# A change to a kernel

A Trainium2 kernel in Tile for eight cores. Each change is traced through the code before it is run; then its result is given, and at the end why.

## The inputs

From the reference program:

~~~python
D_MODEL = 1024
BATCH = 1
SEQ = 4096
DEPTH = 1
D_MIX = D_MODEL
D_POOL = D_MIX // 2
D_MLSTM = D_MIX - D_POOL
POOL_WINDOWS = (2, 4, 8, 16)
N_POOL_GROUPS = len(POOL_WINDOWS)
POOL_GROUP_DIM = D_POOL // N_POOL_GROUPS
N_HEADS = 4
HEAD_DIM = D_MLSTM // N_HEADS
CONV_WIDTH = 4
CHUNK = 128
EPS = 1e-6
OFF_U = 0
OFF_ZP = OFF_U + D_POOL
OFF_Q = OFF_ZP + D_POOL
OFF_K = OFF_Q + D_MLSTM
OFF_V = OFF_K + D_MLSTM
OFF_O = OFF_V + D_MLSTM
OFF_ZM = OFF_O + D_MLSTM
OFF_G = OFF_ZM + D_MLSTM
D_IN_PROJ = OFF_G + 2 * N_HEADS
kernel_name = "hymba_pool_mlstm_adaln_block"
_drawn_inputs = setup_float32
def setup_float32(seed: int = 0) -> dict:
    key = jax.random.key(0)
    ks = jax.random.split(key, 16)
    nrm = jax.random.normal
    f32 = jnp.float32
    x = nrm(ks[0], (BATCH, SEQ, D_MODEL), f32)
    c = nrm(ks[1], (BATCH, D_MODEL), f32)
    norm_g = 1.0 + 0.02 * nrm(ks[2], (DEPTH, D_MODEL), f32)
    w_ada = 0.5 * D_MODEL ** -0.5 * nrm(ks[3], (DEPTH, D_MODEL, 3 * D_MODEL), f32)
    b_ada = 0.01 * nrm(ks[4], (DEPTH, 3 * D_MODEL), f32)
    w_in = D_MODEL ** -0.5 * nrm(ks[5], (DEPTH, D_MODEL, D_IN_PROJ), f32)
    b_igate = 0.1 * nrm(ks[6], (DEPTH, N_HEADS), f32)
    b_fgate = jnp.linspace(3.0, 6.0, N_HEADS, dtype=f32)[None, :] + 0.1 * nrm(ks[7], (DEPTH, N_HEADS), f32)
    b_gates = jnp.concatenate([b_igate, b_fgate], axis=-1)
    conv_w = 0.5 * nrm(ks[8], (DEPTH, CONV_WIDTH, 2 * D_MLSTM), f32)
    conv_b = 0.02 * nrm(ks[9], (DEPTH, 2 * D_MLSTM), f32)
    w_pool = POOL_GROUP_DIM ** -0.5 * nrm(ks[10], (DEPTH, N_POOL_GROUPS, POOL_GROUP_DIM, POOL_GROUP_DIM), f32)
    ls_pool = 1.0 + 0.1 * nrm(ks[11], (DEPTH, D_POOL), f32)
    mh_norm_g = 1.0 + 0.02 * nrm(ks[12], (DEPTH, D_MLSTM), f32)
    w_out = D_MIX ** -0.5 * nrm(ks[13], (DEPTH, D_MIX, D_MODEL), f32)
    final_g = 1.0 + 0.02 * nrm(ks[14], (D_MODEL,), f32)
    return {"x": x, "c": c, "norm_g": norm_g, "w_ada": w_ada, "b_ada": b_ada,
            "w_in": w_in, "b_gates": b_gates, "conv_w": conv_w, "conv_b": conv_b,
            "w_pool": w_pool, "ls_pool": ls_pool, "mh_norm_g": mh_norm_g,
            "w_out": w_out, "final_g": final_g}
def setup_float32(seed=0):
    import zlib
    import numpy as np
    out = dict(_drawn_inputs(seed))
    spreads = {}
    factors = {'norm_g': 8.0,
     'b_ada': 8.0,
     'conv_b': 64.0,
     'ls_pool': 3.945,
     'mh_norm_g': 64.0,
     'final_g': 8.827,
     'conv_w': 3.968}
    for name, (base, spread) in spreads.items():
        noise = np.random.default_rng([zlib.crc32(name.encode()), seed]).standard_normal(out[name].shape)
        drawn = base * np.exp(spread * noise) if base else spread * noise
        out[name] = __import__('jax').numpy.asarray(drawn.astype(out[name].dtype))
    for name, factor in factors.items():
        out[name] = (out[name] * factor).astype(out[name].dtype)
    return out
def setup_inputs():
    return {k: jnp.asarray(v).astype(jnp.bfloat16) for k, v in setup_float32(0).items()}
~~~

## The kernel

This version passes the check below. Parts that the changes do not touch are left out, as marked.

~~~python
import numpy as np
import ml_dtypes
import concourse.bass as bass
from concourse import mybir
from concourse.replica_groups import get_cc_xor_peer_info
F32 = mybir.dt.float32
BF = mybir.dt.bfloat16
AF = mybir.ActivationFunctionType
ALU = mybir.AluOpType
GROUPS = [list(range(8))]
D = 1024
NT = 256
HALO = 16
NH = NT + HALO
EPS = 1e-6
KAPPA = 1.0 / float(np.sqrt(128.0))
OFF = {"u": 0, "zp": 512, "q": 1024, "k": 1536, "v": 2048, "o": 2560, "zm": 3072, "g": 3584}
C_FLAG, C_INV, C_OA, C_OB, C_N = 0, 1, 65, 81, 97
def input_shard_spec():
    ax = ("core_a", "core_b", "hbm")
    return {"w_ada": (None, None, ax), "b_ada": (None, ax)}
def _core_table():
    t = np.zeros((8, 128, C_N), np.float32)
    for r in range(8):
        t[r, :, C_FLAG] = 0.0 if r == 0 else 1.0
        for g in range(4):
            w = 2 ** (g + 1)
            pos = np.arange(1, 17) if r == 0 else np.full(16, 100)
            t[r, :, C_INV + 16 * g:C_INV + 16 * (g + 1)] = 1.0 / np.minimum(pos, w)
        t[r, :, C_OA + r] = 1.0
        t[r, :, C_OB + 8 + r] = 1.0
    return t
def kernel(tc, ins, outs):
    nc = tc.nc
    from contextlib import ExitStack
    with ExitStack() as st:
        cst = st.enter_context(tc.tile_pool(name="cst", bufs=1))
        wk = st.enter_context(tc.tile_pool(name="wk", bufs=2))
        psum = st.enter_context(tc.tile_pool(name="ps", bufs=1, space=bass.MemoryType.PSUM))
        _body(tc, nc, ins, outs, cst, wk, psum, st)
def _body(tc, nc, ins, outs, cst, wk, psum, st):
    setup_cm = tc.tile_pool(name='setup', bufs=1)
    stp = setup_cm.__enter__()
    pid = nc.sync.partition_id()
    x, out = ins["x"], outs[0]
    identb_d = nc.inline_tensor(np.eye(128, dtype=ml_dtypes.bfloat16), name="identb")
    identf_d = nc.inline_tensor(np.eye(128, dtype=np.float32), name="identf")
# ... lines 48 to 67 left out
    def after(inst, prev, sync=True):
        cls = mybir.DependencyClass.Sync if sync else mybir.DependencyClass.NoSync
        tc.add_manual_dep(inst.ins, prev.ins.name, mybir.DependencyInfo(cls, mybir.DependencyReason.DATA), reason="order")
        return inst
    ssx = stp.tile([128, 5], F32, name="ssx")
    nc.vector.memset(ssx[:], 1.0)
    epst = cst.tile([128, 2], F32, name="epst")
    nc.vector.memset(epst[:], EPS)
    mhalf = cst.tile([128, 8], F32, name="mhalf")
    nc.gpsimd.memset(mhalf[:], -0.5)
    prm_r = stp.tile([64, 128], BF, name="prm_r")
    nc.sync.dma_start(out=prm_r[0:8, :], in_=ins["c"][0, :].rearrange("(k p) -> k p", p=128))
    identb = cst.tile([128, 128], BF, name="identb_s")
    nc.scalar.dma_start(out=identb[:], in_=identb_d[:])
    wada = stp.tile([128, 8, 384], BF, name="wada")
    nc.sync.dma_start(out=wada[:], in_=ins["w_ada"][0].rearrange("(k p) c -> p k c", p=128))
    bada = stp.tile([1, 384], BF, name="bada")
    nc.scalar.dma_start(out=bada[:], in_=ins["b_ada"][:, :])
    xt = cst.tile([128, 4, D], BF, name="xt")
    xh = stp.tile([32, D], BF, name="xh")
# ... lines 88 to 98 left out
    ct = cst.tile([128, C_N], F32, name="ct")
    nc.sync.dma_start(out=ct[:], in_=ct_d[bass.ds(pid, 1), :, :].rearrange("o p c -> p (o c)"))
    identf = stp.tile([128, 128], F32, name="identf_s")
    nc.sync.dma_start(out=identf[:], in_=identf_d[:])
    bg = stp.tile([36, 1], BF, name="bg")
# ... lines 104 to 106 left out
    wgr = stp.tile([128, 8, 8], BF, name="w_gr")
    nc.sync.dma_start(out=wgr[:], in_=wv[:, :, OFF["g"]:OFF["g"] + 8])
    wg = stp.tile([128, 8, 64], BF, name="w_g")
    nc.vector.memset(wg[:], 0.0)
    g3 = cst.tile([96, 2, NT], BF, name="g3")
    nc.vector.memset(g3[:], 0.0)
    mn3 = stp.tile([96, 32], BF, name="mn3")
    nc.vector.memset(mn3[:], 0.0)
    rows = stp.tile([36, 2, NT], F32, name="rows")
    nc.vector.memset(rows[:], 0.0)
    lneps = cst.tile([128, 1], F32, name="lneps")
    nc.vector.memset(lneps[:], float(np.log(EPS)))
    ones = stp.tile([4, NT], F32, name="ones")
    nc.vector.memset(ones[:], 1.0)
    def ps_pj(shape, dt=F32):
        return psum.tile(shape, dt, name="pj", tag="pj", bufs=3)
    def ps_tr(shape, dt=BF):
        return psum.tile(shape, dt, name="tr", tag="tr", bufs=1)
    def ps_sd(shape, dt=F32):
        return psum.tile(shape, dt, name="sd", tag="sd", bufs=2)
    def ps_nm(shape, dt=F32):
        return psum.tile(shape, dt, name="nm", tag="nm", bufs=2)
    mm = nc.tensor.matmul
    junk = stp.tile([128, D], BF, name="junk")
    junkd = stp.tile([128, D], BF, name="junkd")
    def square_dve(c):
        nc.vector.scalar_tensor_tensor(out=junkd[:], in0=xt[:, c, :], scalar=1.0, in1=xt[:, c, :], op0=ALU.mult, op1=ALU.mult,
                                       accum_out=ssx[:, c:c + 1])
# ... lines 135 to 137 left out
    with tc.high_priority():
        pt = ps_tr([128, 64])
        nc.tensor.transpose(pt[:, 0:8], prm_r[0:8, :], identb[0:8, 0:8])
        ccol = stp.tile([128, 8], F32, name="ccol")
        nc.vector.tensor_copy(ccol[:], pt[:, 0:8])
        scb = stp.tile([128, 8], BF, name="scb")
# ... lines 144 to 147 left out
        modrow = stp.tile([1, 384], F32, name="modrow")
        modrow_i = nc.vector.tensor_add(modrow[:], mps[:], bada[:])
        modall = stp.tile([8, 384], F32, name="modall")
        with tc.collective(replica_groups=GROUPS, shared_outs=[modall[:]], sems=1) as cc:
            inc = cc.remote_dma_broadcast_einops(modall[:], modrow[:], remote_sem=cc.sems[0],
                                                 repeat="R p c -> S (R p) c")
            cc.wait_inc(cc.sems[0], inc, acquire=[modall[:]])
            mod_trigger = cc.last_trigger
    pieces = []
    win = {}
    def wload(dst, src):
        i = nc.sync.dma_start(out=dst, in_=src)
        after(i, pieces[-2] if len(pieces) >= 2 else mod_trigger)
        pieces.append(i)
    wpool = cst.tile([128, 4, 128], BF, name="wpool")
    gsel_s = stp.tile([8, 3, 128], BF, name="gsel_s")
    fgb = cst.tile([128, D], BF, name="fgb")
    selneg = cst.tile([128, 4, 128], BF, name="selneg_s")
    self_s = stp.tile([4, 4, 128], F32, name="self_s")
    cmask = cst.tile([128, 128], BF, name="cmask_s")
    wmask = stp.tile([128, 2, 128], BF, name="wmask_s")
    for nm in ("k", "v", "q", "u", "zp", "zm", "o"):
        win[nm] = cst.tile([128, 8, 512], BF, name=f"w_{nm}", tag=f"w_{nm}")
# ... lines 171 to 179 left out
    wo = cst.tile([128, 8, D], BF, name="wo")
# ... lines 181 to 183 left out
    rsx = cst.tile([128, 5], F32, name="rsx")
    xn = stp.tile([128, 4, D], BF, name="xn")
    prm = cst.tile([128, 64], F32, name="prm")
    modc = cst.tile([128, 8, 3], F32, name="modc")
    mcf = modc[:].rearrange("p r j -> p (r j)")
    s1 = cst.tile([128, 8], F32, name="s1")
    hM = cst.tile([128, 8, 2 * NH], BF, name="hM")
    hMp = hM[:].rearrange("p k (a c) -> p k a c", a=2)
    hh = stp.tile([128, 8, 2, HALO], F32, name="hh")
    after(nc.scalar.activation(epst[:, 1:2], epst[:, 1:2], AF.Sqrt), silu_c, sync=False)
    def xnorm(c):
        n = 32 if c == 4 else 128
        src = xh[:] if c == 4 else xt[:, c, :]
        if c in (0, 4, 2):
            nc.scalar.activation(junk[0:n, :], src, AF.Square, accum_out=ssx[0:n, c:c + 1])
        elif c == 3:
            square_dve(3)
        nc.scalar.activation(rsx[0:n, c:c + 1], ssx[0:n, c:c + 1], AF.Sqrt, scale=1.0 / D, bias=epst[0:n, 0:1])
        nc.vector.reciprocal(rsx[0:n, c:c + 1], rsx[0:n, c:c + 1])
        nc.vector.tensor_scalar(out=xh[:] if c == 4 else xn[:, c, :], in0=src, scalar1=rsx[0:n, c:c + 1], scalar2=None, op0=ALU.mult)
    tph = ps_tr([128, 8, 32])
    xps = [ps_pj([128, 4, NT], BF), ps_pj([128, 4, NT], BF), ps_pj([128, 4, NT], BF), ps_sd([128, 4, NT], BF)]
    def xpose(c):
        p, i = c // 2, c % 2
        for k in range(8):
            nc.tensor.transpose(xps[2 * p + k // 4][:, k % 4, i * 128:(i + 1) * 128], xn[:, c, k * 128:(k + 1) * 128], identb[:])
    def modulate(p):
        for k in range(8):
            src = xps[2 * p + k // 4][:, k % 4, :]
            if k in (2, 4, 7):
                nc.scalar.activation(hMp[:, k, p, HALO:NH], src, AF.Identity, scale=s1[:, k:k + 1], bias=mcf[:, k:k + 1])
            else:
                nc.vector.tensor_scalar(out=hMp[:, k, p, HALO:NH], in0=src, scalar1=s1[:, k:k + 1], scalar2=mcf[:, k:k + 1],
                                        op0=ALU.mult, op1=ALU.add)
# ... lines 218 to 247 left out
    bgf = stp.tile([36, 1], F32, name="bgf")
    nc.gpsimd.tensor_copy(bgf[0:4, :], bg[0:4, :])
    nc.gpsimd.tensor_scalar(out=bgf[32:36, :], in0=bg[32:36, :], scalar1=-1.0, scalar2=None, op0=ALU.mult)
    sc = cst.tile([128, 8], F32, name="sc")
    nc.gpsimd.tensor_copy(sc[:, 0:4], prm[:, 24:28])
    nc.gpsimd.tensor_scalar(out=sc[:, 4:8], in0=prm[:, 28:32], scalar1=0.5, scalar2=None, op0=ALU.mult)
    last_mm = [None]
    def proj_ch(nm, b, p, lo=0):
        ps = ps_pj([128, NH])
        for k in range(8):
            last_mm[0] = mm(ps[:, lo:NH], win[nm][:, k, b * 128:(b + 1) * 128], hMp[:, k, p, lo:NH], start=(k == 0), stop=(k == 7))
        return ps
    def proj_tok(nm, tt, p):
        ps = ps_pj([128, 512])
        for k in range(8):
            last_mm[0] = mm(ps[:], hMp[:, k, p, HALO + tt * 128:HALO + (tt + 1) * 128], win[nm][:, k, :], start=(k == 0), stop=(k == 7))
        return ps
    def silu_done(i):
        if exp_gate[0] is not None:
            after(i, exp_gate[0], sync=False)
        last_silu[0] = i
    def conv_silu(ps, cb, dst, dve=False):
        acc = wk.tile([128, NT], F32, name="cacc", tag="cacc", bufs=6)
        if dve:
            nc.vector.tensor_scalar(out=acc[:], in0=ps[:, HALO:NH], scalar1=prm[:, 56 + cb:57 + cb], scalar2=prm[:, 16 + cb:17 + cb],
                                    op0=ALU.mult, op1=ALU.add)
        else:
            nc.scalar.activation(acc[:], ps[:, HALO:NH], AF.Identity, scale=prm[:, 32 + 24 + cb:33 + 24 + cb], bias=prm[:, 16 + cb:17 + cb])
        for j in (2, 1, 0):
            nc.vector.scalar_tensor_tensor(out=acc[:], in0=ps[:, HALO - 3 + j:NH - 3 + j], scalar=prm[:, 32 + 8 * j + cb:33 + 8 * j + cb],
                                           in1=acc[:], op0=ALU.mult, op1=ALU.add)
        i = nc.scalar.activation(dst, acc[:], AF.Silu)
        silu_done(i)
    last_silu = [None]
    exp_gate = [None]
    S = [dict() for _ in range(2)]
    gateb = [None]
    late = None
    def POOL(p):
        return cst if p == 0 else late
    def init(p):
        s = S[p]
        s["kT"] = POOL(p).tile([128, 4, NT], BF, name=f"kT{p}")
        s["qT"] = POOL(p).tile([128, 4, NT], BF, name=f"qT{p}")
        s["v1"] = POOL(p).tile([128, 2, 4, 130], BF, name=f"v1{p}")
        nc.gpsimd.memset(s["v1"][:, :, :, 128:130], 1.0)
        s["mixT"] = POOL(p).tile([128, 8, NT], BF, name=f"mixT{p}")
        s["og"] = POOL(p).tile([128, 2, 512], BF, name=f"og{p}")
        s["P"] = POOL(p).tile([128, 4, 384], BF, name=f"P{p}")
        s["cin"] = POOL(p).tile([128, 4, 129], BF, name=f"cin{p}")
        s["sl"] = cst.tile([128, 4, 129], BF, name=f"sl{p}")
        s["qt"] = s["qT"]
        s["yo"] = []
    def K(p, b):
        conv_silu(proj_ch("k", b, p, HALO - 4), 4 + b, S[p]["kT"][:, b, :], dve=(p == 1))
    def Q(p, b):
        conv_silu(proj_ch("q", b, p, HALO - 4), b, S[p]["qT"][:, b, :])
    def V(p, tt):
        ps = proj_tok("v", tt, p)
        dst, src = S[p]["v1"][:, tt, :, 0:128], ps[:].rearrange("p (h v) -> p h v", h=4)
        if p == 0:
            nc.scalar.copy(dst, src)
        else:
            nc.vector.tensor_copy(dst, src)
    def U(p, g):
        pu = proj_ch("u", g, p)
        u = wk.tile([128, NH], F32, name="u", tag="u", bufs=2)
        nc.scalar.copy(u[:], pu[:, 0:NH])
        cur, lo = u, 0
        for lev in range(g + 1):
            sh = 1 << lev
            nxt = wk.tile([128, NH], F32, name="ul", tag="ul", bufs=3)
            nlo = lo + sh
            S[p]["last_u"] = nc.gpsimd.tensor_tensor(out=nxt[:, nlo:NH], in0=cur[:, nlo:NH], in1=cur[:, nlo - sh:NH - sh], op=ALU.add)
            cur, lo = nxt, nlo
        pl = wk.tile([128, NT], BF, name="pl", tag="pl", bufs=4)
        iw = 1.0 / (2 << g)
        nc.vector.scalar_tensor_tensor(out=pl[:], in0=cur[:, HALO:NH], scalar=iw, in1=u[:, HALO:NH], op0=ALU.mult, op1=ALU.subtract)
        if p == 0:
            t16 = wk.tile([128, 16], F32, name="t16")
            nc.vector.tensor_mul(t16[:], cur[:, HALO:HALO + 16], ct[:, C_INV + 16 * g:C_INV + 16 * (g + 1)])
            nc.vector.tensor_sub(pl[:, 0:16], t16[:], u[:, HALO:HALO + 16])
        S[p][f"pl{g}"] = pl
    def ZP(p, g):
        pz = proj_ch("zp", g, p, HALO)
        zs = wk.tile([128, NT], BF, name="zs", tag="zs", bufs=4)
        silu_done(nc.scalar.activation(zs[:], pz[:, HALO:NH], AF.Silu))
        S[p][f"zs{g}"] = zs
    def PB(p, g):
        py = ps_sd([128, NT])
        mm(py[:], wpool[:, g, :], S[p][f"pl{g}"][:], start=True, stop=True)
        nc.vector.scalar_tensor_tensor(out=S[p]["mixT"][:, g, :], in0=py[:], scalar=sc[:, g:g + 1], in1=S[p][f"zs{g}"][:],
                                       op0=ALU.mult, op1=ALU.mult)
    def Z(p, tt):
        pz = proj_tok("zm", tt, p)
        t1 = wk.tile([128, 512], BF, name="ot1", tag="ot1", bufs=2)
        silu_done(nc.scalar.activation(t1[:], pz[:], AF.Silu))
        S[p][f"t1{tt}"] = t1
    def O(p, tt):
        po = proj_tok("o", tt, p)
        th2 = wk.tile([128, 512], BF, name="oth", tag="oth", bufs=2)
        silu_done(nc.scalar.activation(th2[:], po[:], AF.Tanh, scale=0.5))
        nc.vector.scalar_tensor_tensor(out=S[p]["og"][:, tt, :], in0=th2[:], scalar=1.0, in1=S[p][f"t1{tt}"][:], op0=ALU.add, op1=ALU.mult)
    def fold():
        for k in range(8):
            for n in range(2):
                sl = slice(n * 512, (n + 1) * 512)
                f = nc.gpsimd.tensor_tensor(out=wo[:, k, sl], in0=wo[:, k, sl], in1=gateb[0][:, sl], op=ALU.mult)
                if k == 0 and n == 0:
                    after(f, S[0]["last_u"], sync=False)
    def a2a(dst, src):
        with tc.collective(replica_groups=GROUPS, shared_outs=[dst[:]], sems=1) as cc:
            inc = cc.remote_dma_broadcast_einops(dst[:].rearrange("p h v -> p (h v)"), src[:].rearrange("p h v -> p (h v)"),
                                                 remote_sem=cc.sems[0], rearrange="R (S p) c -> S (R p) c", sizes={"S": 8})
            cc.wait_inc(cc.sems[0], inc, acquire=[dst[:]])
            return cc.last_trigger
    def ST(p):
        s = S[p]
        vw = cst.tile([128, 2, 4, 130], BF, name="vw")
        for tt in range(2):
            for h in range(4):
                nc.vector.tensor_scalar(out=vw[:, tt, h, :], in0=s["v1"][:, tt, h, :],
                                        scalar1=wse[:, 2 * p + tt, h:h + 1], scalar2=None, op0=ALU.mult)
        kt = wk.tile([128, 2, 4, 128], BF, name="ktok", tag="ktok", bufs=1)
        for tt in range(2):
            tp = ps_tr([128, 4, 128])
            for h in range(4):
                nc.tensor.transpose(tp[:, h, :], s["kT"][:, h, tt * 128:(tt + 1) * 128], identb[:])
            nc.vector.tensor_copy(kt[:, tt], tp[:])
        cs = cst.tile([128, 4, 129], BF, name="cs")
        for hp in range(2):
            ps = ps_nm([128, 2, 129])
            for hh_ in range(2):
                h = 2 * hp + hh_
                for tt in range(2):
                    mm(ps[:, hh_, :], kt[:, tt, h, :], vw[:, tt, h, 0:129], start=(tt == 0), stop=(tt == 1))
            nc.vector.tensor_copy(cs[:, 2 * hp:2 * hp + 2, :], ps[:])
        with tc.high_priority():
            a2a(s["sl"], cs)
    def CB(p):
        s = S[p]
        cc_ = cst.tile([128, 4, 129], BF, name="ccomb")
        terms = [(WC[0], S[0]["sl"])] if p == 0 else [(WC[1], S[0]["sl"]), (WC[2], s["sl"])]
        for hp in range(2):
            ps = ps_nm([128, 2, 129])
            for hh_ in range(2):
                h = 2 * hp + hh_
                for n, (W, sl) in enumerate(terms):
                    mm(ps[:, hh_, :], W[:, h, :], sl[:, h, :], start=(n == 0), stop=(n == len(terms) - 1))
            nc.vector.tensor_copy(cc_[:, 2 * hp:2 * hp + 2, :], ps[:])
        with tc.high_priority():
            s["trig"] = a2a(s["cin"], cc_)
    def DEC(p, h):
        dp = ps_sd([128, 3, 128])
        mm(dp[:, 0:2, :], selneg[0:96, h, :], g3[:, p, :].rearrange("k (a c) -> k a c", a=2), start=True, stop=False)
        mm(dp[:, 2, :], selneg[0:96, h, :], g3[:, p, 128:256], start=False, stop=False)
        mm(dp[:, 0:3:2, :], identb[:], cmask[:].unsqueeze(1).to_broadcast([128, 2, 128]), start=False, stop=True)
        E = S[p]["P"][:, h, :]
        after(nc.scalar.activation(E[:, 0:256], dp[:, 0:2, :].rearrange("p a c -> p (a c)"), AF.Exp, bias=cols[:, 2 * p, h:h + 1]),
              pre_exp, sync=False)
        exp_gate[0] = nc.scalar.activation(E[:, 256:384], dp[:, 2, :], AF.Exp, bias=cols[:, 2 * p + 1, h:h + 1])
    def SC(p, h):
        s = S[p]
        bq = ps_sd([128, NT])
        mm(bq[:], selneg[0:4, h, :], er[:, p, :], start=True, stop=True)
        sp = ps_sd([128, 384])
        mm(sp[:, 0:256], s["kT"][:, h, 0:128], s["qT"][:, h, :], start=True, stop=True)
        mm(sp[:, 256:384], s["kT"][:, h, 128:256], s["qT"][:, h, 128:256], start=True, stop=True)
        nc.vector.scalar_tensor_tensor(out=s["P"][:, h, :], in0=sp[:], scalar=KAPPA, in1=s["P"][:, h, :], op0=ALU.mult, op1=ALU.mult)
        nc.vector.scalar_tensor_tensor(out=s["qt"][:, h, :], in0=s["qT"][:, h, :], scalar=-KAPPA, in1=bq[:], op0=ALU.mult, op1=ALU.mult)
    def NM(p, tt):
        s = S[p]
        mp = wk.tile([128, 4, 128], BF, name="mp", tag="mp", bufs=2)
        ssq = wk.tile([128, 4], F32, name="ssq")
        dd = wk.tile([128, 4], F32, name="dd")
        nps = []
        for hp in range(2):
            ps = ps_nm([128, 2, 129]) if tt == 0 else ps_sd([128, 2, 129])
            nps.append(ps)
            for hh_ in range(2):
                h = 2 * hp + hh_
                blk = [(0, tt * 128)] if tt == 0 else [(0, 128), (1, 256)]
                for n, (sb, c0) in enumerate(blk):
                    mm(ps[:, hh_, :], s["P"][:, h, c0:c0 + 128], s["v1"][:, sb, h, 0:129], start=(n == 0), stop=False)
                mm(ps[:, hh_, :], s["qt"][:, h, tt * 128:(tt + 1) * 128], s["cin"][:, h, :], start=False, stop=True)
        for hp in range(2):
            for hh_ in range(2):
                h = 2 * hp + hh_
                jk = wk.tile([128, 128], BF, name="jk")
                nc.scalar.activation(jk[:], nps[hp][:, hh_, 0:128], AF.Square, accum_out=ssq[:, h:h + 1])
            nc.scalar.activation(dd[:, 2 * hp:2 * hp + 2], nps[hp][:, :, 128], AF.Square, scale=EPS ** 0.5)
        nc.vector.tensor_max(dd[:], dd[:], e3[:, 2 * p + tt, :])
        nc.vector.scalar_tensor_tensor(out=ssq[:], in0=ssq[:], scalar=1.0 / 128, in1=dd[:], op0=ALU.mult, op1=ALU.add)
        rs = wk.tile([128, 4], F32, name="rs")
        nc.vector.tensor_scalar(out=ssq[:], in0=ssq[:], scalar1=1e-36, scalar2=None, op0=ALU.add)
        nc.gpsimd.tensor_tensor(out=rs[:], in0=ssq[:], in1=mhalf[:, 0:4], op=ALU.pow)
        for h in range(4):
            nc.vector.scalar_tensor_tensor(out=mp[:, h, :], in0=nps[h // 2][:, h % 2, 0:128], scalar=rs[:, h:h + 1],
                                           in1=s["og"][:, tt, h * 128:(h + 1) * 128], op0=ALU.mult, op1=ALU.mult)
        s[f"mp{tt}"] = mp
    def T(p, tt):
        s = S[p]
        tp = ps_tr([128, 4, 128])
        for h in range(4):
            nc.tensor.transpose(tp[:, h, :], s[f"mp{tt}"][:, h, :], identb[:])
        for h in range(4):
            nc.scalar.activation(s["mixT"][:, 4 + h, tt * 128:(tt + 1) * 128], tp[:, h, :], AF.Copy, scale=sc[:, 4 + h:5 + h])
    def PR(p, tt, prev=None):
        s = S[p]
        i = 2 * p + tt
        y = wk.tile([128, D], F32, name="y", tag="y", bufs=1)
        yf = wk.tile([128, D], F32, name="yf", tag="yf", bufs=1)
        yss = wk.tile([128, 3], F32, name="yss")
        jk2 = wk.tile([128, 512], BF, name="jk2", bufs=1)
        yo = late.tile([128, D], BF, name=f"yo{tt}", tag=f"yo{tt}", bufs=1)
        hs = [slice(0, 512), slice(512, 1024)]
        pss = [ps_pj([128, 512]) for _ in range(2)]
        for n, half in ((0, 0), (1, 0), (0, 1), (1, 1)):
            for ch in range(4 * half, 4 * half + 4):
                mm(pss[n][:], s["mixT"][:, ch, tt * 128:(tt + 1) * 128], wo[:, ch, hs[n]], start=(ch == 0), stop=(ch == 7))
        for n in range(2):
            ad = nc.vector.tensor_add(y[:, hs[n]], pss[n][:], xt[:, i, hs[n]])
            sq = nc.scalar.activation(jk2[:], y[:, hs[n]], AF.Square, accum_out=yss[:, n:n + 1])
            if n == 0 and prev is not None:
                after(ad, prev[0], sync=False)
                after(sq, prev[1], sync=False)
        for n in range(2):
            nc.vector.tensor_mul(yf[:, hs[n]], y[:, hs[n]], fgb[:, hs[n]])
        yr = wk.tile([128, 2], F32, name="yr")
        if p == 0:
            nc.vector.tensor_scalar(out=yr[:, 0:1], in0=yss[:, 0:1], scalar1=yss[:, 1:2], scalar2=1.0 / D, op0=ALU.add, op1=ALU.mult)
            nc.vector.tensor_scalar(out=yr[:, 0:1], in0=yr[:, 0:1], scalar1=EPS, scalar2=None, op0=ALU.add)
            nc.gpsimd.tensor_tensor(out=yr[:, 1:2], in0=yr[:, 0:1], in1=mhalf[:, 0:1], op=ALU.pow)
        else:
            nc.vector.tensor_add(yss[:, 2:3], yss[:, 0:1], yss[:, 1:2])
            after(nc.scalar.activation(yr[:, 0:1], yss[:, 2:3], AF.Sqrt, scale=1.0 / D, bias=epst[:, 0:1]), last_silu[0], sync=False)
            nc.vector.reciprocal(yr[:, 1:2], yr[:, 0:1])
        a = nc.vector.tensor_scalar(out=yo[:, hs[0]], in0=yf[:, hs[0]], scalar1=yr[:, 1:2], scalar2=None, op0=ALU.mult)
        b = nc.scalar.activation(yo[:, hs[1]], yf[:, hs[1]], AF.Copy, scale=yr[:, 1:2])
        s["yo"].append(yo)
        return a, b
    outv = out[0].rearrange("(p r t q) d -> p t q r d", p=2, r=8, t=2, q=128)
    ARM_ENG = [mybir.EngineType.Pool, mybir.EngineType.SP]
    SG = ((1, 2, 3), (4, 5), (6, 7))
    arrive = [sum(bin(get_cc_xor_peer_info(r, r).peer_dma_mask).count("1") for r in g) for g in SG]
    def recv_tiles(p):
        if p == 0:
            g = S[0]["gat"]
            return [[g[:, tt, 0:3, :], g[:, tt, 3:5, :], g[:, tt, 5:7, :]] for tt in range(2)]
        t = {nm: cst.tile([128, 4, D], BF, name=f"gb{nm}", tag=f"w_{nm}") for nm in ("k", "v", "q", "o")}
        return [[t[a][:, 0:3, :], t[b][:, 0:2, :], t[b][:, 2:4, :]] for a, b in (("k", "v"), ("q", "o"))]
    def send_out(p, hold=None, body=None):
        rt = recv_tiles(p)
        shared = [S[0]["gat"][:]] if p == 0 else [g for tt in range(2) for g in rt[tt]]
        with tc.collective(replica_groups=GROUPS, shared_outs=shared, sems=6, alternate_barrier_sems=True, stream="o") as cc:
            if hold is not None:
                tc.add_manual_dep(cc.barrier_signals[0], hold.ins.name,
                                  mybir.DependencyInfo(mybir.DependencyClass.NoSync, mybir.DependencyReason.DATA), reason="order")
            if body is not None:
                body()
            cc.wait_entry_barrier(synchronizes=shared)
            for arm in tc.SwitchCoreId(ARM_ENG, n=128):
                r = arm.logical % 8
                for tt in range(2):
                    yo = S[p]["yo"][tt]
                    if r == 0:
                        nc.sync.dma_start(out=outv[p, tt][:, 0], in_=yo[:])
                        for gi_, gr in enumerate(SG):
                            cc.wait_inc(cc.sems[3 * tt + gi_], arrive[gi_], acquire=[rt[tt][gi_]])
                            nc.sync.dma_start(out=outv[p, tt][:, gr[0]:gr[-1] + 1], in_=rt[tt][gi_])
                    else:
                        pr = get_cc_xor_peer_info(arm.logical, r)
                        gi_ = [n for n, gr in enumerate(SG) if r in gr][0]
                        cc.remote_dma(rt[tt][gi_][:, r - SG[gi_][0], :], yo[:], remote_sem=cc.sems[3 * tt + gi_], pid=pr.peer_pid,
                                      routing_id=pr.peer_routing_id, dma_engine_mask=pr.peer_dma_mask)
    init(0)
    K(0, 0)
    K(0, 1)
    hp = tc.high_priority()
    hp.__enter__()
    gps = ps_sd([64, 2, NT])
    for k in range(8):
        mm(gps[:], wg[:, k, :], hMp[:, k, :, HALO:NH], start=(k == 0), stop=(k == 7))
    gi, gf = gps[0:4], gps[32:36]
    lf = stp.tile([4, 2, NT], F32, name="lf")
    nc.scalar.activation(lf[:], gf, AF.Softplus, scale=-1.0, bias=bgf[32:36, 0:1])
    bc = stp.tile([4, 2, NT], F32, name="bc")
    av = rows[0:4]
    gl = stp.tile([4, 2, NT], F32, name="gl")
    for p in range(2):
        nc.vector.tensor_tensor_scan(bc[:, p, :], ones[:], lf[:, p, :], 0.0, ALU.mult, ALU.subtract)
    nc.vector.scalar_tensor_tensor(out=av, in0=gi, scalar=bgf[0:4, 0:1], in1=bc[:], op0=ALU.add, op1=ALU.subtract)
    for p in range(2):
        nc.vector.tensor_tensor_scan(gl[:, p, :], ones[:], av[:, p, :], -1e30, ALU.mult, ALU.max)
    gs = stp.tile([4, 2, 2], F32, name="gs")
    nc.vector.tensor_copy(gs[:, :, 0:1], bc[:, :, NT - 1:NT])
    nc.vector.tensor_copy(gs[:, :, 1:2], gl[:, :, NT - 1:NT])
    ga = stp.tile([4, 8, 4], F32, name="ga")
# ... lines 546 to 548 left out
        cc.wait_inc(cc.sems[0], inc, acquire=[ga[:]])
        gate_trigger = cc.last_trigger
    hp.__exit__(None, None, None)
    K(0, 2)
    V(0, 0)
    K(0, 3)
    V(0, 1)
    Q(0, 0)
    U(0, 0)
    Q(0, 1)
    U(0, 1)
    Q(0, 2)
    U(0, 2)
    Q(0, 3)
    U(0, 3)
    ZP(0, 0)
    Z(0, 0)
    ZP(0, 1)
    O(0, 0)
    ZP(0, 2)
    PB(0, 0)
    Z(0, 1)
    PB(0, 1)
    ZP(0, 3)
    PB(0, 2)
    O(0, 1)
    PB(0, 3)
    modb = stp.tile([8, 384], BF, name="modb")
    nc.vector.tensor_copy(modb[:], modall[:])
    gateb[0] = cst.tile([128, D], BF, name="gateb")
    pos = 0
    for i, (c0, c1) in enumerate(((128, 384), (0, 384), (0, 384))):
        gp = ps_pj([128, 384])
        mm(gp[:, 0:c1 - c0], gsel_s[:, i, :], modb[:, c0:c1], start=True, stop=True)
        nc.scalar.copy(gateb[0][:, pos:pos + c1 - c0], gp[:, 0:c1 - c0])
        pos += c1 - c0
    hp = tc.high_priority()
    hp.__enter__()
    pre_exp = last_silu[0]
    for p in range(2):
        nc.vector.tensor_scalar(out=rows[32:36, p, :], in0=av[:, p, :], scalar1=gl[:, p, NT - 1:NT], scalar2=None, op0=ALU.subtract)
    gv = ga[:].rearrange("h r (p b) -> h p r b", b=2)
    Bv = stp.tile([4, 16], F32, name="Bv")
    nc.vector.tensor_copy(Bv[:].rearrange("h (p r) -> h p r", p=2), gv[:, :, :, 0])
    cB = stp.tile([4, 16], F32, name="cB")
    nc.vector.tensor_tensor_scan(cB[:], ones[:, 0:16], Bv[:], 0.0, ALU.mult, ALU.add)
    cBx = stp.tile([4, 16], F32, name="cBx")
    nc.vector.tensor_sub(cBx[:], cB[:], Bv[:])
    MN = stp.tile([4, 33], F32, name="MN")
    X = MN[:, 17:33]
# ... lines 599 to 602 left out
    own = stp.tile([4, 4], F32, name="own")
    tmp16 = stp.tile([4, 16], F32, name="tmp16")
    mcs = stp.tile([4, 16], F32, name="mcs")
# ... lines 606 to 609 left out
    gg = gl
# ... lines 611 to 615 left out
    g3m = stp.tile([4, 2, NT], BF, name="g3m")
# ... lines 617 to 619 left out
    mnw = stp.tile([4, 32], F32, name="mnw")
    mnb = stp.tile([4, 32], BF, name="mnb")
# ... lines 622 to 628 left out
    rowe = stp.tile([4, 2, NT], F32, name="rowe")
    nc.vector.tensor_add(rowe[:], bc[:], gg[:])
    xe = stp.tile([96, 2, 8, 16], BF, name="xe")
    nc.vector.tensor_copy(xe[:], mn3[:, 16:32].rearrange("k (p r) -> k p r", p=2).unsqueeze(3).to_broadcast([96, 2, 8, 16]))
    hp.__exit__(None, None, None)
    cols = cst.tile([128, 4, 64], F32, name="cols")
    cp = ps_tr([128, 4, 36], F32)
    for i in range(4):
        nc.tensor.transpose(cp[:, i, :], rows[:, i // 2, (i % 2) * 128:(i % 2 + 1) * 128], identf[0:36, 0:36])
    nc.vector.tensor_copy(cols[:, :, 0:36], cp[:])
    wse = cst.tile([128, 4, 4], F32, name="wse")
    after(nc.scalar.activation(wse[:], cols[:, :, 32:36], AF.Exp), pre_exp, sync=False)
    er = cst.tile([4, 2, NT], BF, name="er")
    for p in range(2):
        after(nc.scalar.activation(er[:, p, :], gg[:, p, :], AF.Exp, scale=-1.0, bias=own[:, p:p + 1]), pre_exp, sync=False)
    e3 = cst.tile([128, 4, 4], F32, name="e3")
    ce = ps_tr([128, 4, 4], F32)
    for i in range(4):
        nc.tensor.transpose(ce[:, i, :], rowe[:, i // 2, (i % 2) * 128:(i % 2 + 1) * 128], identf[0:4, 0:4])
    nc.vector.tensor_scalar(out=e3[:], in0=ce[:], scalar1=-43.0, scalar2=None, op0=ALU.max)
    after(nc.scalar.activation(e3[:], e3[:], AF.Exp, scale=-2.0, bias=lneps[:]), pre_exp, sync=False)
    WC = []
    for n, (ps_, pd, mk) in enumerate(((0, 0, 1), (0, 1, 0), (1, 1, 1))):
        wp = ps_sd([128, 4, 128])
        mm(wp[:], xe[:, ps_].rearrange("k r d -> k (r d)"), selneg[0:96], start=True, stop=False)
        mm(wp[:], identb[:], wmask[:, mk, :].unsqueeze(1).to_broadcast([128, 4, 128]), start=False, stop=False)
        for h in range(4):
            mm(wp[:, h, :].rearrange("p (r d) -> p r d", d=16), selneg[0:96, h, :],
               mn3[:, 8 * pd:8 * pd + 8].unsqueeze(2).to_broadcast([96, 8, 16]), start=False, stop=(h == 3))
        W = cst.tile([128, 4, 128], BF, name=f"WC{n}")
        after(nc.scalar.activation(W[:], wp[:], AF.Exp), pre_exp, sync=False)
        WC.append(W)
    setup_cm.__exit__(None, None, None)
    late = st.enter_context(tc.tile_pool(name="late", bufs=1))
    S[0]["gat"] = late.tile([128, 2, 7, D], BF, name="gat")
    init(1)
    fold()
    DEC(0, 0)
    DEC(0, 1)
    K(1, 0)
    DEC(0, 2)
    K(1, 1)
    DEC(0, 3)
    ST(0)
    K(1, 2)
    DEC(1, 0)
    K(1, 3)
    DEC(1, 1)
    V(1, 0)
    DEC(1, 2)
    V(1, 1)
    DEC(1, 3)
    SC(0, 0)
    SC(0, 1)
    U(1, 0)
    SC(0, 2)
    SC(0, 3)
    U(1, 1)
    CB(0)
    U(1, 2)
    U(1, 3)
    ST(1)
    Q(1, 0)
    Q(1, 1)
    Q(1, 2)
    Q(1, 3)
    NM(0, 0)
    ZP(1, 0)
    ZP(1, 1)
    NM(0, 1)
    CB(1)
    ZP(1, 2)
    ZP(1, 3)
    T(0, 0)
    PR(0, 0)
    for h in range(4):
        SC(1, h)
    T(0, 1)
    PR(0, 1)
    for g in range(4):
        PB(1, g)
    Z(1, 0)
    O(1, 0)
    pe_order.__exit__(None, None, None)
    send_out(0, S[1]["trig"])
    pe_order = tc.manual_schedule(engines={mybir.EngineType.PE})
    pe_order.__enter__()
    NM(1, 0)
    Z(1, 1)
    O(1, 1)
    NM(1, 1)
    T(1, 0)
    def last_tiles():
        e = PR(1, 0)
        T(1, 1)
        PR(1, 1, e)
        pe_order.__exit__(None, None, None)
    send_out(1, None, last_tiles)
~~~

## The check

Each version is built for the chip and then run in the instruction-level simulator with its race detector on. The run must end, and the outputs must be finite and agree with the reference within bounds. A version can fail by a data race, a semaphore race, a deadlock, NaN or inf, wrong values, a read of memory that it has not written, or a refusal by the build. The simulator fills memory that was never written with NaN and refuses most reads of bytes that still belong to an earlier tile. Tile gives a tile its slot at its first write; tiles of one tag take their slots in the order in which the code first writes them, while other ready work may be reordered; a deadlock over slots is found when the kernel is built. The race detector takes semaphore waits and drains, with what follows from them, as order. Queue order serves between TensorE's matmuls and transposes, except in the row-tile case below; on another engine it does not order a compute instruction's write after an earlier compute instruction's read, whatever the distance. It also counts as data races, when nothing orders them, two engines on one PSUM bank and 32-partition quadrant, reads included; two matmuls from different row tiles of one tiling mode into one bank and quadrant; and two Pool instructions in which different Q7 cores both read or both write the same 16 partitions, the cores being counted from each operand's start partition. A wait on an engine's compute instruction covers its earlier compute instructions. Most reads of SBUF or PSUM bytes last written under another tensor's name are refused, padding included.

## Change 1, to the kernel above

~~~diff
--- before.py
+++ after.py
@@ -262,11 +262,20 @@
         for k in range(8):
             last_mm[0] = mm(ps[:], hMp[:, k, p, HALO + tt * 128:HALO + (tt + 1) * 128], win[nm][:, k, :], start=(k == 0), stop=(k == 7))
         return ps
-    def silu_done(i):
-        if exp_gate[0] is not None:
-            after(i, exp_gate[0], sync=False)
-        last_silu[0] = i
-    def conv_silu(ps, cb, dst, dve=False):
+    silus, exps, softplus = [], [], [None]
+    def silu(*a, **k):
+        i = nc.scalar.activation(*a, **k)
+        if exps:
+            after(i, exps[-1], sync=False)
+        elif softplus[0] is not None:
+            after(i, softplus[0], sync=False)
+        silus.append(i)
+    def exp(*a, **k):
+        i = nc.scalar.activation(*a, **k)
+        for j in (exps[-1:] or silus):
+            after(i, j, sync=False)
+        exps.append(i)
+    def conv(ps, cb, dve=False):
         acc = wk.tile([128, NT], F32, name="cacc", tag="cacc", bufs=6)
         if dve:
             nc.vector.tensor_scalar(out=acc[:], in0=ps[:, HALO:NH], scalar1=prm[:, 56 + cb:57 + cb], scalar2=prm[:, 16 + cb:17 + cb],
@@ -276,10 +285,7 @@
         for j in (2, 1, 0):
             nc.vector.scalar_tensor_tensor(out=acc[:], in0=ps[:, HALO - 3 + j:NH - 3 + j], scalar=prm[:, 32 + 8 * j + cb:33 + 8 * j + cb],
                                            in1=acc[:], op0=ALU.mult, op1=ALU.add)
-        i = nc.scalar.activation(dst, acc[:], AF.Silu)
-        silu_done(i)
-    last_silu = [None]
-    exp_gate = [None]
+        return acc
     S = [dict() for _ in range(2)]
     gateb = [None]
     late = None
@@ -299,9 +305,12 @@
         s["qt"] = s["qT"]
         s["yo"] = []
     def K(p, b):
-        conv_silu(proj_ch("k", b, p, HALO - 4), 4 + b, S[p]["kT"][:, b, :], dve=(p == 1))
+        S[p][f"ka{b}"] = conv(proj_ch("k", b, p, HALO - 4), 4 + b, dve=(p == 1))
+    def KS(p, b):
+        silu(S[p]["kT"][:, b, :], S[p][f"ka{b}"][:], AF.Silu)
     def Q(p, b):
-        conv_silu(proj_ch("q", b, p, HALO - 4), b, S[p]["qT"][:, b, :])
+        acc = conv(proj_ch("q", b, p, HALO - 4), b)
+        silu(S[p]["qT"][:, b, :], acc[:], AF.Silu)
     def V(p, tt):
         ps = proj_tok("v", tt, p)
         dst, src = S[p]["v1"][:, tt, :, 0:128], ps[:].rearrange("p (h v) -> p h v", h=4)
@@ -331,7 +340,7 @@
     def ZP(p, g):
         pz = proj_ch("zp", g, p, HALO)
         zs = wk.tile([128, NT], BF, name="zs", tag="zs", bufs=4)
-        silu_done(nc.scalar.activation(zs[:], pz[:, HALO:NH], AF.Silu))
+        silu(zs[:], pz[:, HALO:NH], AF.Silu)
         S[p][f"zs{g}"] = zs
     def PB(p, g):
         py = ps_sd([128, NT])
@@ -341,12 +350,12 @@
     def Z(p, tt):
         pz = proj_tok("zm", tt, p)
         t1 = wk.tile([128, 512], BF, name="ot1", tag="ot1", bufs=2)
-        silu_done(nc.scalar.activation(t1[:], pz[:], AF.Silu))
+        silu(t1[:], pz[:], AF.Silu)
         S[p][f"t1{tt}"] = t1
     def O(p, tt):
         po = proj_tok("o", tt, p)
         th2 = wk.tile([128, 512], BF, name="oth", tag="oth", bufs=2)
-        silu_done(nc.scalar.activation(th2[:], po[:], AF.Tanh, scale=0.5))
+        silu(th2[:], po[:], AF.Tanh, scale=0.5)
         nc.vector.scalar_tensor_tensor(out=S[p]["og"][:, tt, :], in0=th2[:], scalar=1.0, in1=S[p][f"t1{tt}"][:], op0=ALU.add, op1=ALU.mult)
     def fold():
         for k in range(8):
@@ -361,19 +370,22 @@
                                                  remote_sem=cc.sems[0], rearrange="R (S p) c -> S (R p) c", sizes={"S": 8})
             cc.wait_inc(cc.sems[0], inc, acquire=[dst[:]])
             return cc.last_trigger
+    def STA(p, tt):
+        s = S[p]
+        if tt == 0:
+            s["kt"] = wk.tile([128, 2, 4, 128], BF, name="ktok", tag="ktok", bufs=2)
+        tp = ps_tr([128, 4, 128])
+        for h in range(4):
+            nc.tensor.transpose(tp[:, h, :], s["kT"][:, h, tt * 128:(tt + 1) * 128], identb[:])
+        nc.vector.tensor_copy(s["kt"][:, tt], tp[:])
     def ST(p):
         s = S[p]
+        kt = s["kt"]
         vw = cst.tile([128, 2, 4, 130], BF, name="vw")
         for tt in range(2):
             for h in range(4):
                 nc.vector.tensor_scalar(out=vw[:, tt, h, :], in0=s["v1"][:, tt, h, :],
                                         scalar1=wse[:, 2 * p + tt, h:h + 1], scalar2=None, op0=ALU.mult)
-        kt = wk.tile([128, 2, 4, 128], BF, name="ktok", tag="ktok", bufs=1)
-        for tt in range(2):
-            tp = ps_tr([128, 4, 128])
-            for h in range(4):
-                nc.tensor.transpose(tp[:, h, :], s["kT"][:, h, tt * 128:(tt + 1) * 128], identb[:])
-            nc.vector.tensor_copy(kt[:, tt], tp[:])
         cs = cst.tile([128, 4, 129], BF, name="cs")
         for hp in range(2):
             ps = ps_nm([128, 2, 129])
@@ -403,9 +415,8 @@
         mm(dp[:, 2, :], selneg[0:96, h, :], g3[:, p, 128:256], start=False, stop=False)
         mm(dp[:, 0:3:2, :], identb[:], cmask[:].unsqueeze(1).to_broadcast([128, 2, 128]), start=False, stop=True)
         E = S[p]["P"][:, h, :]
-        after(nc.scalar.activation(E[:, 0:256], dp[:, 0:2, :].rearrange("p a c -> p (a c)"), AF.Exp, bias=cols[:, 2 * p, h:h + 1]),
-              pre_exp, sync=False)
-        exp_gate[0] = nc.scalar.activation(E[:, 256:384], dp[:, 2, :], AF.Exp, bias=cols[:, 2 * p + 1, h:h + 1])
+        exp(E[:, 0:256], dp[:, 0:2, :].rearrange("p a c -> p (a c)"), AF.Exp, bias=cols[:, 2 * p, h:h + 1])
+        exp(E[:, 256:384], dp[:, 2, :], AF.Exp, bias=cols[:, 2 * p + 1, h:h + 1])
     def SC(p, h):
         s = S[p]
         bq = ps_sd([128, NT])
@@ -480,7 +491,7 @@
             nc.gpsimd.tensor_tensor(out=yr[:, 1:2], in0=yr[:, 0:1], in1=mhalf[:, 0:1], op=ALU.pow)
         else:
             nc.vector.tensor_add(yss[:, 2:3], yss[:, 0:1], yss[:, 1:2])
-            after(nc.scalar.activation(yr[:, 0:1], yss[:, 2:3], AF.Sqrt, scale=1.0 / D, bias=epst[:, 0:1]), last_silu[0], sync=False)
+            after(nc.scalar.activation(yr[:, 0:1], yss[:, 2:3], AF.Sqrt, scale=1.0 / D, bias=epst[:, 0:1]), silus[-1], sync=False)
             nc.vector.reciprocal(yr[:, 1:2], yr[:, 0:1])
         a = nc.vector.tensor_scalar(out=yo[:, hs[0]], in0=yf[:, hs[0]], scalar1=yr[:, 1:2], scalar2=None, op0=ALU.mult)
         b = nc.scalar.activation(yo[:, hs[1]], yf[:, hs[1]], AF.Copy, scale=yr[:, 1:2])
@@ -521,8 +532,8 @@
                         cc.remote_dma(rt[tt][gi_][:, r - SG[gi_][0], :], yo[:], remote_sem=cc.sems[3 * tt + gi_], pid=pr.peer_pid,
                                       routing_id=pr.peer_routing_id, dma_engine_mask=pr.peer_dma_mask)
     init(0)
-    K(0, 0)
-    K(0, 1)
+    K(0,0)
+    K(0,1)
     hp = tc.high_priority()
     hp.__enter__()
     gps = ps_sd([64, 2, NT])
@@ -530,7 +541,7 @@
         mm(gps[:], wg[:, k, :], hMp[:, k, :, HALO:NH], start=(k == 0), stop=(k == 7))
     gi, gf = gps[0:4], gps[32:36]
     lf = stp.tile([4, 2, NT], F32, name="lf")
-    nc.scalar.activation(lf[:], gf, AF.Softplus, scale=-1.0, bias=bgf[32:36, 0:1])
+    softplus[0] = nc.scalar.activation(lf[:], gf, AF.Softplus, scale=-1.0, bias=bgf[32:36, 0:1])
     bc = stp.tile([4, 2, NT], F32, name="bc")
     av = rows[0:4]
     gl = stp.tile([4, 2, NT], F32, name="gl")
@@ -549,42 +560,22 @@
         cc.wait_inc(cc.sems[0], inc, acquire=[ga[:]])
         gate_trigger = cc.last_trigger
     hp.__exit__(None, None, None)
-    K(0, 2)
-    V(0, 0)
-    K(0, 3)
-    V(0, 1)
-    Q(0, 0)
-    U(0, 0)
-    Q(0, 1)
-    U(0, 1)
-    Q(0, 2)
-    U(0, 2)
-    Q(0, 3)
-    U(0, 3)
-    ZP(0, 0)
-    Z(0, 0)
-    ZP(0, 1)
-    O(0, 0)
-    ZP(0, 2)
-    PB(0, 0)
-    Z(0, 1)
-    PB(0, 1)
-    ZP(0, 3)
-    PB(0, 2)
-    O(0, 1)
-    PB(0, 3)
-    modb = stp.tile([8, 384], BF, name="modb")
-    nc.vector.tensor_copy(modb[:], modall[:])
-    gateb[0] = cst.tile([128, D], BF, name="gateb")
-    pos = 0
-    for i, (c0, c1) in enumerate(((128, 384), (0, 384), (0, 384))):
-        gp = ps_pj([128, 384])
-        mm(gp[:, 0:c1 - c0], gsel_s[:, i, :], modb[:, c0:c1], start=True, stop=True)
-        nc.scalar.copy(gateb[0][:, pos:pos + c1 - c0], gp[:, 0:c1 - c0])
-        pos += c1 - c0
+    KS(0,0)
+    KS(0,1)
+    K(0,2)
+    KS(0,2)
+    V(0,0)
+    K(0,3)
+    KS(0,3)
+    V(0,1)
+    Q(0,0)
+    Q(0,1)
+    U(0,0)
+    Q(0,2)
+    U(0,1)
+    Q(0,3)
     hp = tc.high_priority()
     hp.__enter__()
-    pre_exp = last_silu[0]
     for p in range(2):
         nc.vector.tensor_scalar(out=rows[32:36, p, :], in0=av[:, p, :], scalar1=gl[:, p, NT - 1:NT], scalar2=None, op0=ALU.subtract)
     gv = ga[:].rearrange("h r (p b) -> h p r b", b=2)
@@ -631,22 +622,19 @@
     xe = stp.tile([96, 2, 8, 16], BF, name="xe")
     nc.vector.tensor_copy(xe[:], mn3[:, 16:32].rearrange("k (p r) -> k p r", p=2).unsqueeze(3).to_broadcast([96, 2, 8, 16]))
     hp.__exit__(None, None, None)
+    STA(0,0)
+    STA(0,1)
+    U(0,2)
     cols = cst.tile([128, 4, 64], F32, name="cols")
     cp = ps_tr([128, 4, 36], F32)
     for i in range(4):
         nc.tensor.transpose(cp[:, i, :], rows[:, i // 2, (i % 2) * 128:(i % 2 + 1) * 128], identf[0:36, 0:36])
     nc.vector.tensor_copy(cols[:, :, 0:36], cp[:])
     wse = cst.tile([128, 4, 4], F32, name="wse")
-    after(nc.scalar.activation(wse[:], cols[:, :, 32:36], AF.Exp), pre_exp, sync=False)
+    exp(wse[:], cols[:, :, 32:36], AF.Exp)
     er = cst.tile([4, 2, NT], BF, name="er")
     for p in range(2):
-        after(nc.scalar.activation(er[:, p, :], gg[:, p, :], AF.Exp, scale=-1.0, bias=own[:, p:p + 1]), pre_exp, sync=False)
-    e3 = cst.tile([128, 4, 4], F32, name="e3")
-    ce = ps_tr([128, 4, 4], F32)
-    for i in range(4):
-        nc.tensor.transpose(ce[:, i, :], rowe[:, i // 2, (i % 2) * 128:(i % 2 + 1) * 128], identf[0:4, 0:4])
-    nc.vector.tensor_scalar(out=e3[:], in0=ce[:], scalar1=-43.0, scalar2=None, op0=ALU.max)
-    after(nc.scalar.activation(e3[:], e3[:], AF.Exp, scale=-2.0, bias=lneps[:]), pre_exp, sync=False)
+        exp(er[:, p, :], gg[:, p, :], AF.Exp, scale=-1.0, bias=own[:, p:p + 1])
     WC = []
     for n, (ps_, pd, mk) in enumerate(((0, 0, 1), (0, 1, 0), (1, 1, 1))):
         wp = ps_sd([128, 4, 128])
@@ -656,70 +644,108 @@
             mm(wp[:, h, :].rearrange("p (r d) -> p r d", d=16), selneg[0:96, h, :],
                mn3[:, 8 * pd:8 * pd + 8].unsqueeze(2).to_broadcast([96, 8, 16]), start=False, stop=(h == 3))
         W = cst.tile([128, 4, 128], BF, name=f"WC{n}")
-        after(nc.scalar.activation(W[:], wp[:], AF.Exp), pre_exp, sync=False)
+        exp(W[:], wp[:], AF.Exp)
         WC.append(W)
+    e3 = cst.tile([128, 4, 4], F32, name="e3")
+    ce = ps_tr([128, 4, 4], F32)
+    for i in range(4):
+        nc.tensor.transpose(ce[:, i, :], rowe[:, i // 2, (i % 2) * 128:(i % 2 + 1) * 128], identf[0:4, 0:4])
+    nc.vector.tensor_scalar(out=e3[:], in0=ce[:], scalar1=-43.0, scalar2=None, op0=ALU.max)
+    exp(e3[:], e3[:], AF.Exp, scale=-2.0, bias=lneps[:])
+    modb = stp.tile([8, 384], BF, name="modb")
+    nc.vector.tensor_copy(modb[:], modall[:])
+    gateb[0] = cst.tile([128, D], BF, name="gateb")
+    pos = 0
+    for i, (c0, c1) in enumerate(((128, 384), (0, 384), (0, 384))):
+        gp = ps_pj([128, 384])
+        mm(gp[:, 0:c1 - c0], gsel_s[:, i, :], modb[:, c0:c1], start=True, stop=True)
+        nc.scalar.copy(gateb[0][:, pos:pos + c1 - c0], gp[:, 0:c1 - c0])
+        pos += c1 - c0
     setup_cm.__exit__(None, None, None)
     late = st.enter_context(tc.tile_pool(name="late", bufs=1))
     S[0]["gat"] = late.tile([128, 2, 7, D], BF, name="gat")
     init(1)
+    ST(0)
+    DEC(0,0)
+    U(0,3)
+    DEC(0,1)
+    DEC(0,2)
+    K(1,0)
+    DEC(0,3)
+    DEC(1,0)
+    K(1,1)
+    DEC(1,1)
+    DEC(1,2)
+    K(1,2)
+    DEC(1,3)
+    K(1,3)
+    KS(1,0)
+    KS(1,1)
+    KS(1,2)
+    KS(1,3)
+    V(1,0)
+    V(1,1)
     fold()
-    DEC(0, 0)
-    DEC(0, 1)
-    K(1, 0)
-    DEC(0, 2)
-    K(1, 1)
-    DEC(0, 3)
-    ST(0)
-    K(1, 2)
-    DEC(1, 0)
-    K(1, 3)
-    DEC(1, 1)
-    V(1, 0)
-    DEC(1, 2)
-    V(1, 1)
-    DEC(1, 3)
-    SC(0, 0)
-    SC(0, 1)
-    U(1, 0)
-    SC(0, 2)
-    SC(0, 3)
-    U(1, 1)
+    STA(1,0)
+    STA(1,1)
+    ZP(0,0)
     CB(0)
-    U(1, 2)
-    U(1, 3)
     ST(1)
-    Q(1, 0)
-    Q(1, 1)
-    Q(1, 2)
-    Q(1, 3)
-    NM(0, 0)
-    ZP(1, 0)
-    ZP(1, 1)
-    NM(0, 1)
+    ZP(0,1)
+    PB(0,0)
+    ZP(0,2)
+    PB(0,1)
+    ZP(0,3)
+    PB(0,2)
+    SC(0,0)
+    Z(0,0)
+    PB(0,3)
+    SC(0,1)
+    O(0,0)
+    SC(0,2)
+    Q(1,0)
+    SC(0,3)
+    Q(1,1)
     CB(1)
-    ZP(1, 2)
-    ZP(1, 3)
-    T(0, 0)
-    PR(0, 0)
-    for h in range(4):
-        SC(1, h)
-    T(0, 1)
-    PR(0, 1)
-    for g in range(4):
-        PB(1, g)
-    Z(1, 0)
-    O(1, 0)
+    U(1,0)
+    NM(0,0)
+    Z(0,1)
+    U(1,1)
+    O(0,1)
+    NM(0,1)
+    Q(1,2)
+    U(1,2)
+    T(0,0)
+    Q(1,3)
+    T(0,1)
+    PR(0,0)
+    U(1,3)
+    PR(0,1)
+    SC(1,0)
+    ZP(1,0)
+    SC(1,1)
+    ZP(1,1)
     pe_order.__exit__(None, None, None)
     send_out(0, S[1]["trig"])
     pe_order = tc.manual_schedule(engines={mybir.EngineType.PE})
     pe_order.__enter__()
-    NM(1, 0)
-    Z(1, 1)
-    O(1, 1)
-    NM(1, 1)
-    T(1, 0)
+    SC(1,2)
+    ZP(1,2)
+    SC(1,3)
+    ZP(1,3)
+    Z(1,0)
+    O(1,0)
+    PB(1,0)
+    NM(1,0)
+    PB(1,1)
+    PB(1,2)
+    PB(1,3)
+    T(1,0)
     def last_tiles():
         e = PR(1, 0)
+        NM(1, 1)
+        Z(1, 1)
+        O(1, 1)
         T(1, 1)
         PR(1, 1, e)
         pe_order.__exit__(None, None, None)
~~~

### Trace

1. The hunks in order.
 - `silu_done`, `last_silu` and `exp_gate` become `silu`, `exp`, `silus`, `exps` and `softplus`. These are NoSync order edges between ACT instructions; no buffers.
 - `conv_silu` becomes `conv`, which returns `acc` (tag `cacc`, bufs 6). `K` stores it as `ka{b}` and the new `KS` applies Silu into `kT`. `Q` does both.
 - `ZP`, `Z` and `O` call `silu`, with unchanged operands.
 - `STA` takes the transposes out of `ST`: PSUM tag `tr` (bufs 1), SBUF tag `ktok` from bufs 1 to 2.
 - `DEC` uses `exp`. The Sqrt in `PR` hangs on `silus[-1]`. Softplus is recorded.
 - The `p=0` section is reordered, `modb`/`gateb` and `e3` move later, and `pre_exp` goes.
 - The main schedule is reordered: `ZP(0,*)`, `Z(0,*)`, `O(0,*)` and `PB(0,*)` now come after the exps.
 - The tail is reordered: `NM(1,1)`, `Z(1,1)` and `O(1,1)` move into `last_tiles`, in that order.

2. Can the ACT edges form a cycle? `exp` takes `exps[-1:] or silus`, so the first exp (`wse`) follows every silu created so far: `KS(0,0..3)` and `Q(0,0..3)`, eight in all. Each of those has an edge to Softplus, since `softplus[0]` is set before `KS(0,0)`. Later exps chain as `wse`, `er` twice, three `W`, `e3`, then DEC in code order. Later silus follow the latest exp created before them. Every edge points to an earlier instruction in the code, so the edges alone close no cycle.

3. `cacc`: does deferring Silu exhaust six slots? `K(0,0)` and `K(0,1)` hold two until Softplus is done. Softplus needs `gps`, which takes an `sd` bank and not a `cacc` slot. At the middle trip `K(1,0..3)` hold four until `KS(1,*)`, which follow `DEC(1,3)`. No `Q` or fifth `K` lies in that interval. The PSUM source in `pj` is released after the three taps, not after Silu, so PE is not held by the delay. At most four of six are held at once; this closes.

4. `ktok` and `tr`: `STA(0,0)` creates `s["kt"]` and `STA(0,1)` fills `kt[:, 1]`. `ST(0)` reads both halves afterwards. `kT[:, h]` is written by `KS(0,0..3)` before `STA(0,0)`, and by `KS(1,*)` before `STA(1,0)`. Each `tr` tile of `STA` is emptied by a Vector copy before the next one; `cp` and `ce` are emptied by Vector too. The second `ktok` slot adds 128 partitions of 2·4·128·2 = 2048 bytes each; the total cannot be formed with lines left out.

5. `nm` and `sd`: the order is `ST(0)`, `CB(0)`, `ST(1)`, `CB(1)`, `NM(0,0)`, each taking two `nm` tiles that Vector or ACT empties. `NM(0,1)` takes both `sd` banks until its `mp` products finish. Those need `og[:,1]` of `p=0`, from `O(0,1)`, whose matmuls stand before `NM(0,1)` on PE and use `pj`. No wait points backwards.

6. `pl`, `zs`, `ot1`, `mp`: `U(0,0..3)` hold four `pl` slots, which `PB(0,0..3)` read. `U(1,0)` stands after `PB(0,3)`, so its slot is released by earlier code. `zs` pairs `ZP(0,g)` with `PB(0,g)`, and `ZP(1,0)` comes after `PB(0,3)`. `ot1` holds at most two, each read by the `O` of its tile. `mp` holds two, read by `T(0,0)` and `T(0,1)`.

7. Who writes each moved read for `p=0`? `PB(0,0)` reads `zs0` from `ZP(0,0)` and `pl0` from `U(0,0)`. `SC(0,*)` reads `P` from `DEC(0,*)` and `er`, both earlier. `NM(0,0)` reads `og[:,0]` from `O(0,0)`, `cin` from `CB(0)`, and `P` and `qt` from `SC(0,*)`. `PR(0,0)` reads `mixT` chunks 0–3 from `PB(0,*)` and 4–7 from `T(0,0)`, and `wo` after `fold()`. `fold` needs `S[0]["last_u"]`, set by `U(0,3)` before it, and `gateb`, also before it. All close.

8. The same question for `p=1` before the last collective. `SC(1,2)` and `SC(1,3)` precede `NM(1,0)`. `Z(1,0)` and `O(1,0)` precede it too, so `og[:, 0, :]` is written by `out=S[p]["og"][:, tt, :]` with `tt=0`. `PB(1,0..3)` and `T(1,0)` precede `PR(1,0)`. These close.

9. Now the trips in `last_tiles`: `e = PR(1, 0)`, `NM(1, 1)`, `Z(1, 1)`, `O(1, 1)`, `T(1, 1)`, `PR(1, 1, e)`. Does `NM(1,1)` read something that `O(1,1)` produces? Its last loop has `in1=s["og"][:, tt, h * 128:(h + 1) * 128]` with `tt=1`, so h = 0 reads columns 0–127 of `og[:, 1]`, h = 1 reads 128–255, and h = 3 reads 384–511. The only printed writer of that half is `O(1,1)`: `out=S[p]["og"][:, tt, :]`, `tt=1`. It comes two calls later in the code.
 The tile is made in `init(1)` from `late`, with no memset; only `v1` gets one there. `O(1,0)` wrote half 0 only. The first exchange (`O(0,1)`) wrote the `p=0` tile, a different tile from `cst`.

10. Could the scheduler still put the write first? Dependencies follow the code's order of accesses. The read comes first and the write second, so the pair is a write after a read: `O(1,1)`'s Vector instruction must wait for `NM(1,1)`'s. The read therefore runs before any write of `og[:, 1]` on every schedule. Queue reordering cannot repair it.
 What do those bytes hold? `late` is opened right after `setup_cm.__exit__`, so its tiles may lie where setup tiles lay, in which case the bytes carry another tensor's name. Otherwise they were never written. Both are refused reads by the check's rules; no finite value is legitimately there.

11. Does a slot deadlock come earlier, at build? `recv_tiles(1)` makes `gbo` with `tag=f"w_{nm}"`, `nm="o"`, sharing the single slot with `win["o"]`. `O(1,1)` reads `win["o"]` inside `body()`, after the collective is opened. Before the change, its last reader preceded `send_out(1)`. The question is whether anything that `O(1,1)` needs waits on `gbo`'s slot. `O(1,1)`'s matmuls need `hMp`, `win["o"]` and a `pj` bank, and PE is ordered by code. Its ACT and Vector parts need `ot1` and `th2`. None names `gbo`, `gbk`, `gbv` or `gbq`. `cc.wait_entry_barrier` and the arrivals come after `body()`. The signals at collective entry would merely be issued late, after `win["o"]` is free. How the builder treats a shared tile whose slot is still busy at entry is not shown, so this stays a possible deadlock and not an established one.

12. The remaining order edges: the Sqrt of `PR(1,0)` follows `silus[-1]`, at that moment `O(1,0)`'s Tanh. A Silu and Tanh follow it later, which costs table switches but changes no value. PSUM for `NM(1,1)`: two `sd` tiles, with `PB(1,3)` already drained. `T(1,1)` reads `mp1`, which is built from the unwritten gate. Uses of `pre_exp` or `last_silu` in the left-out lines cannot be checked.

13. Weighing. The certain fault is the read of `og[:, 1, :]` of the second half in `NM(1,1)` ahead of `O(1,1)`: present on every schedule and in all four heads. The possible one is the slot of `w_o` at the collective's entry, for which the printed lines close no cycle. The order edges, tags and the other moved reads hold. The forecast is a refused read of memory not written under that tile's name.

Verdict before the run: it reads memory that it has not written, or goes out of bounds (chance of passing: 3 in 100).

### Result

The version read memory that it had not written, or went out of bounds.

~~~text
concourse.bass_interp.WorkerFailure: Worker process crashed during simulation: 1 (exit code 1), 2 (exit code 1), 3 (exit code 1), 4 (exit code 1), 5 (exit code 1), 6 (exit code 1), 7 (exit code 1), 8 (exit code 1)
Worker 1 raised RuntimeError: Attempt to read data for sbuf tensor og1_688 (id: 118) accessed memory that's potentially conflicting with
- gl_379 (line 547, id: 67)
- gs_385 (line 553, id: 68)
- ga_388 (line 556, id: 69)
~~~

## Trying a fix

Steps 9 and 10 found this. `og1_688` (id 118) is the `og` tile of `p=1`; `gl_379`, `gs_385` and `ga_388` (lines 547, 553, 556; ids 67 to 69) are setup tiles beneath it. `NM(1, 1)` must follow `O(1, 1)`; `Z(1, 1)` stays ahead of `O(1, 1)`.

~~~diff
--- before.py
+++ after.py
@@ -744,7 +744,7 @@
     def last_tiles():
         e = PR(1, 0)
-        NM(1, 1)
         Z(1, 1)
         O(1, 1)
+        NM(1, 1)
         T(1, 1)
         PR(1, 1, e)
~~~

`O(1, 1)` now writes all 512 columns of `og[:, 1]` before the four products of `NM(1, 1)` read them. The calls stay inside `last_tiles`, and tile counts and space are unchanged. `Z` and `O` use `pj`, `NM` uses `sd`, so no PSUM cycle appears. The remaining risk is a fault hidden behind the refused read. A pass is likely. Chance of passing: 84 in 100.

The patched version passed the check.

The run confirms the order `Z(1, 1)`, `O(1, 1)`, `NM(1, 1)` and shows no second fault, at the slot of `w_o` or elsewhere; the patched version was not run on a chip. The patch cures the fault. It gives up the place of `NM(1, 1)`'s matmuls ahead of those of `Z(1, 1)` and `O(1, 1)`. Moving `Z(1, 1)` and `O(1, 1)` before `PR(1, 0)` would also put the write first.

## Why change 1 failed

Tile takes dependencies in code order, so a read placed before its only writer becomes a write after a read, and no schedule puts the write first. The check's rule on bytes of an earlier tile then decides. Before the change `O(1,1)` preceded `NM(1,1)`, which protected the read.

A chip would compute with whatever bytes lay there: the gate of the second token half of `p=1` would be wrong in all four heads (not run).

The trace in hindsight. Steps 9 and 10 decided it, and both hold. The result settles step 10's alternative in part: some of the bytes carry other tiles' names.

Step 11 left a build deadlock over the slot of `w_o` open; that doubt is settled, since the simulation ran and the patched version passed. Step 12 could not check left-out lines for `pre_exp` or `last_silu`; the patched version passed with them as they are.

To carry over. When a reorder moves a producer call such as `O(1, 1)` behind a consumer such as `NM(1, 1)`, check for each part of a buffer that the consumer reads which call writes it first in code order, since a read placed before its writer becomes a write-after-read that no schedule repairs.
